# A change to a kernel

A Trainium2 kernel in Tile. Each change is traced through the code before it is run; then its result is given, and at the end why.

## The inputs

From the reference program:

~~~python
D_MODEL = 1024
BATCH = 1
SEQ = 256
DEPTH = 2
GRID_W = 64
ROPE_THETA = 10000.0
EPS = 1e-6
Q_BLOCK = 128
MLA_HEADS = 8
MLA_Q_LORA = 256
MLA_KV_LORA = 128
MLA_NOPE = 64
MLA_ROPE = 32
MLA_V = 64
MLA_QK = MLA_NOPE + MLA_ROPE
GQA_HEADS = 8
GQA_KV_HEADS = 2
GQA_HEAD_DIM = 64
POOL_WINDOWS = (2, 4, 8, 16)
POOL_GROUPS = 4
POOL_GROUP = 128
POOL_WIDTH = POOL_GROUPS * POOL_GROUP
N_BRANCH = 3
MLA_OUT = MLA_HEADS * MLA_V
GQA_OUT = GQA_HEADS * GQA_HEAD_DIM
D_FF = 2816
CONV_W = 3
IN_SIZES = (MLA_Q_LORA, MLA_KV_LORA, MLA_ROPE,
            GQA_HEADS * GQA_HEAD_DIM, GQA_KV_HEADS * GQA_HEAD_DIM, GQA_KV_HEADS * GQA_HEAD_DIM,
            POOL_WIDTH, N_BRANCH * D_MODEL)
IN_WIDTH = (MLA_Q_LORA + MLA_KV_LORA + MLA_ROPE
            + (GQA_HEADS + 2 * GQA_KV_HEADS) * GQA_HEAD_DIM
            + POOL_WIDTH + N_BRANCH * D_MODEL)
PLE_DIM = 256
HEAD_DIM = 64
DIFF_HEADS = 4
DSA_HEADS = 8
IDX_HEADS = 8
IDX_DIM = 64
TOPK_MAX = 256
N_GROUPS = 4
D_EXPERT = 256
def setup_inputs(seed=0):
    out = dict(first_inputs(seed))
    for name, value in second_inputs(seed + 1).items():
        if name != "x":
            out[name + "_2"] = value
    return out
def setup_inputs(seed=0):
    import zlib
    import numpy as np
    out = dict(_drawn_inputs(seed))
    spreads = {}
    factors = {'mla_q_norm_g': 2.944,
     'mla_q_head_g': 2.921,
     'mla_k_head_g': 2.713,
     'gqa_q_head_g': 3.018,
     'gqa_k_head_g': 2.96,
     'ffn_conv_b': 2.801,
     'diff_subln_g_2': 8.0,
     'ln1_g_2': 2.866,
     'ln1_b_2': 2.937,
     'b_route_group_2': 8.0,
     'b_route_expert_2': 8.0,
     'ln2_g_2': 3.539,
     'ln2_b_2': 3.038}
    for name, (base, spread) in spreads.items():
        noise = np.random.default_rng([zlib.crc32(name.encode()), seed]).standard_normal(out[name].shape)
        drawn = base * np.exp(spread * noise) if base else spread * noise
        out[name] = __import__('jax').numpy.asarray(drawn.astype(out[name].dtype))
    for name, factor in factors.items():
        out[name] = (out[name] * factor).astype(out[name].dtype)
    return out
~~~

## The kernel

This version passes the check below. Parts that the changes do not touch are left out, as marked.

~~~python
import math
from contextlib import ExitStack, nullcontext
import numpy as np
import concourse.bass as bass
import concourse.tile as tile
from concourse import mybir
F32 = mybir.dt.float32
F32R = mybir.dt.float32r
I32 = mybir.dt.int32
AF = mybir.ActivationFunctionType
ALU = mybir.AluOpType
AX = mybir.AxisListType
PSUM = bass.MemoryType.PSUM
P = 128
S = 256
# ... lines 16 to 22 left out
CAP = 32
# ... lines 24 to 27 left out
T_AN, T_FN, T_PS, T_CW, T_CB, T_QN, T_KVN, T_SUB, T_LG, T_LB = 0, 8, 16, 20, 152, 196, 198, 199, 200, 208
# ... lines 29 to 43 left out
class Merge:
# ... lines 45 to 47 left out
    def gate(self, b, cb):
        def f():
            net = self.net
            g = self.g[b, cb] = net.big([P, 4, S], name="gate")
# ... lines 52 to 55 left out
    def add(self, b, cb):
        def f():
# ... lines 58 to 60 left out
            first, last = b == self.order[0], b == self.order[-1]
            if first:
                self.m[cb] = net.big([P, 4, S], name="m")
            if last and self.parts is None:
                self.parts = net.new_h()
            def done(j, ps):
                g = self.g[b, cb][:, 2 * j:2 * j + 2]
                m = self.m[cb][:, 2 * j:2 * j + 2]
                if first:
                    nc.vector.scalar_tensor_tensor(m, g, 1.0, ps, op0=ALU.add, op1=ALU.mult)
                    return
                u = net.t2([P, 2, S])
                nc.vector.scalar_tensor_tensor(u, g, 1.0, ps, op0=ALU.add, op1=ALU.mult)
                nc.gpsimd.tensor_add(m, m, u)
                if last:
# ... lines 76 to 80 left out
class Net:
    def __init__(self, ctx, tc, ins, out, ring=6, hl=4, nb4=13, dbg=None):
        self.tc, self.nc, self.i, self.out, self.dbg = tc, tc.nc, ins, out, dbg or {}
        pool = lambda name, bufs, **k: ctx.enter_context(tc.tile_pool(name=name, bufs=bufs, **k))
        self.cp = pool("cp", 1)
        self.ring = pool("ring", ring)
        self.hl = pool("hl", hl)
        self.b4 = pool("b4", nb4)
# ... lines 89 to 91 left out
        self.acc = pool("acc", 4, space=PSUM)
# ... lines 93 to 99 left out
    def nm(self, s):
        self.n += 1
        return f"{s}_{self.n}"
    def big(self, shape, dt=F32, name="b"):
        return self.b4.tile(shape, dt, tag="b4", name=self.nm(name))
    def tmp(self, tag, shape, dt=F32, bufs=None):
        return self.tp.tile(shape, dt, tag=tag, name=self.nm(tag), **({"bufs": bufs} if bufs else {}))
# ... lines 107 to 112 left out
    def pacc(self):
        return self.acc.tile([P, 512], F32, tag="acc", name=self.nm("acc"))
    def pw(self):
        return self.w.tile([P, 512], F32, tag="w", name=self.nm("w"))
    def load_raw(self, src, shape):
        t = self.ring.tile([P, 2048], F32, tag="ring", name=self.nm("ring"))
# ... lines 119 to 131 left out
        at = (l * cols + c0) * rows + k0 * P * n
# ... lines 133 to 140 left out
    def unit(self, src):
# ... lines 142 to 145 left out
        step = -(-a // -(-a * per // 1024))
        for k in range(0, a, step):
            m = min(step, a - k)
# ... lines 149 to 153 left out
    def mm3(self, out, a, b, start, stop):
        mm = self.nc.tensor.matmul
        mm(out, a[0], b[0], start=start, stop=False)
        mm(out, a[0], b[1], start=False, stop=False)
        mm(out, a[1], b[0], start=False, stop=stop)
# ... lines 159 to 162 left out
    def proj_tok(self, xs, w, nk, c0, n, done):
        acc = [self.pacc() for _ in range(2)]
        step = min(4, nk)
        for k0 in range(0, nk, step):
            u = self.unit((w, k0, step, c0, n))
            for t in range(2):
                for k in range(step):
                    self.mm3(acc[t][:, :n], xs(k0 + k, t), u[k], k0 + k == 0, k0 + k == nk - 1)
        self.flush()
        for t in range(2):
            done(t, acc[t])
    def proj_feat(self, x, w, nk, c0, done):
        n = 2048 // nk
        for c in range(0, 512, n):
            u = self.unit((w, 0, nk, c0 + c, n))
            for j in range(n // 256):
                ps = self.pacc()
# ... lines 180 to 182 left out
    def feat_pair(self, ps, x, u, c, cut=1):
        n = S // cut
        for t in range(cut):
            for f in range(2):
                for k in range(len(u)):
                    wt = [part[:, c + f * P:c + (f + 1) * P] for part in u[k]]
                    self.mm3(ps[:, f * S + t * n:f * S + (t + 1) * n], wt, [v[:, t * n:(t + 1) * n] for v in x(k)],
                             k == 0, k == len(u) - 1)
    def proj_full(self, xs, srcs, nu, done):
        acc = [[self.pacc() for _ in range(2)] for _ in range(2)]
        for i in range(nu - 2):
            self.full_step(acc, xs, srcs, [i], nu)
        self.full_step(acc, xs, srcs, [nu - 2, nu - 1], nu)
        for t in range(2):
            for c in range(2):
                done(t, c, acc[t][c])
    def full_step(self, acc, xs, srcs, steps, nu):
        us = [self.unit(srcs(i)) for i in steps]
        for t in range(2):
            for i, u in zip(steps, us):
                for c in range(2):
                    for k in range(2):
                        wt = [part[:, c * 512:(c + 1) * 512] for part in u[k]]
                        self.mm3(acc[t][c], xs(2 * i + k, t), wt, i == 0 and k == 0, i == nu - 1 and k == 1)
    def to_parts(self, hh, ll, ps, scale=None):
        nc = self.nc
        if scale is None:
# ... lines 210 to 222 left out
    def transpose_x(self, src, gcol=None):
        nc = self.nc
        hh, ll = self.new_h()
        for t in range(2):
            sl = slice(t * P, (t + 1) * P)
            for j in range(2):
                ps = self.pw().rearrange("p (a b) -> p a b", a=4)
# ... lines 230 to 232 left out
                if gcol is None:
# ... lines 234 to 238 left out
    def rms_transpose(self, gcol):
        nc = self.nc
        xn = []
        for t in range(2):
# ... lines 243 to 247 left out
            with self.tc.issue_after(self.last_pow) if t else nullcontext():
                nc.gpsimd.tensor_scalar(rs, ss[:, 0:1], ss[:, 1:2], D * EPS, op0=ALU.add, op1=ALU.add)
            self.last_pow = nc.gpsimd.tensor_tensor(rs, rs, self.half[:, :1], op=ALU.pow).ins
            v = self.big([P, D], name="xn")
# ... lines 252 to 278 left out
    def softmax_T(self, lq, rk, scale, mask=None):
        nc = self.nc
        ps = self.pw()
        nk = [P, S] if mask is not None else [S, S]
# ... lines 283 to 289 left out
        if mask is None:
# ... lines 291 to 293 left out
        else:
            src = self.t2([P, 512])
            for t in range(2):
                sl = slice(off[t], off[t] + nk[t])
                nc.vector.tensor_tensor_reduce(src[:, sl], ps[:, sl], mask[:, sl], 1.0, -3e38, ALU.add, ALU.max,
                                               mx[:, t:t + 1])
            nc.vector.tensor_scalar(nm, mx, -scale, None, op0=ALU.mult)
        for t in range(2):
            sl = slice(off[t], off[t] + nk[t])
            sc = scale if mask is not None else scale[:, t:t + 1]
# ... lines 304 to 312 left out
    def probs_T(self, pr, causal):
        nc = self.nc
        ps = self.pw()
# ... lines 316 to 328 left out
    def rsqrt(self, dst, src, eps):
        nc = self.nc
        nc.gpsimd.tensor_scalar(dst, src, eps, None, op0=ALU.add)
# ... lines 332 to 338 left out
    def pair_out(self, pts, vs, causal, hh, ll):
        nc = self.nc
        ps = self.pw()
# ... lines 342 to 350 left out
    def weave(*gens):
        seqs = [list(g) for g in gens]
        order = sorted(((i + 0.5) / len(s), n, i) for n, s in enumerate(seqs) for i in range(len(s)))
        for _, n, i in order:
            seqs[n][i]()
    def first_layer(self, l):
# ... lines 357 to 371 left out
        with self.tc.issue_after(self.last_pow):
# ... lines 373 to 380 left out
        def rope(dst, src, tab, t, nh, half, bt, add):
# ... lines 382 to 386 left out
            add(dst, dst, bt)
# ... lines 388 to 390 left out
        pq, pkv = self.pw(), self.pw()
# ... lines 392 to 410 left out
        cH = self.big([P, 3, S], F32R, "cH")
        cL = self.big([P, 3, S], F32R, "cL")
# ... lines 413 to 418 left out
        gqT = self.big([P, 4, S], name="gqT")
# ... lines 420 to 426 left out
        def gqa_q(t, ps):
# ... lines 428 to 438 left out
            def f():
                tr = self.pw()
# ... lines 441 to 444 left out
        def gqa_kv(t, ps):
# ... lines 446 to 455 left out
            def f():
                tr = self.pw()
# ... lines 458 to 464 left out
        qT = [self.big([96, 4, S], name="qT") for _ in range(2)]
        kT = [self.big([96, 4, S], name="kT") for _ in range(2)]
        vm = self.big([P, 2, 8, 64], name="vm")
        def head_T(dst, src, t):
            def f():
                tr = self.pw()
# ... lines 471 to 484 left out
        def kv_half(t, hf, ps):
# ... lines 486 to 490 left out
            nc.vector.tensor_scalar(s4, s4, ss[:, t, 2:3], 96 * EPS, op0=ALU.add, op1=ALU.add)
# ... lines 492 to 497 left out
        def up(w, nk, k0, n, fn):
            u = self.unit((w, 0, nk, 0, 2 * n))
            acc = {}
            for t in range(2):
                for hf in range(2):
                    ps = acc[t, hf] = self.pacc()
# ... lines 504 to 507 left out
            for (t, hf), ps in acc.items():
# ... lines 509 to 511 left out
        pa = self.big([P, 4, 272], name="pa")
# ... lines 513 to 518 left out
        def pool_branch():
            po.extend(self.big([P, 4, S], F32R, "po") for _ in range(2))
            pb = self.big([P, 4, 272], name="pb")
            pc = self.big([P, 3, 272], name="pc")
            add = nc.gpsimd.tensor_add
            add(pb[:, :, 1:272], pa[:, :, 0:271], pa[:, :, 1:272])
            add(pc[:, :, 2:271], pb[:, 1:, 1:270], pb[:, 1:, 3:272])
            add(pb[:, 2:, 4:269], pc[:, 1:, 2:267], pc[:, 1:, 6:271])
            add(pc[:, 2:, 8:265], pb[:, 3:, 4:261], pb[:, 3:, 12:269])
# ... lines 528 to 534 left out
            for j in range(2):
                ps = self.pw()
# ... lines 537 to 565 left out
        def alloc(parts, name):
            return lambda: parts.extend(self.big([P, 4, S], F32R, name) for _ in range(2))
# ... lines 568 to 573 left out
        self.weave([alloc(og, "og")] + [gqa_head(h) for h in range(8)],
                   [mg.gate(2, 1), pool_branch, mg.gate(1, 0), mg.add(2, 0), mg.add(2, 1)])
        self.weave([alloc(om, "om")] + [mla_head(h) for h in range(8)],
                   [mg.gate(1, 1), mg.add(1, 0), mg.add(1, 1), mg.gate(0, 0), mg.gate(0, 1)])
        mg.add(0, 0)()
        mg.add(0, 1)()
# ... lines 580 to 584 left out
    def residual(self, mh, ml, w, alpha):
        nc = self.nc
        def done(t, cb, ps):
            xv = self.x[:, t, cb * 512:(cb + 1) * 512]
            if alpha is None:
                nc.vector.tensor_add(xv, xv, ps)
            else:
                nc.vector.scalar_tensor_tensor(xv, xv, alpha, ps, op0=ALU.mult, op1=ALU.add)
        self.proj_full(lambda k, t: (mh[:, k, t * P:(t + 1) * P], ml[:, k, t * P:(t + 1) * P]),
                       lambda u: (w, 2 * u, 2, 0, D), 4, done)
    def ffn(self, l):
# ... lines 596 to 601 left out
        acc = [[self.pacc() for _ in range(2)] for _ in range(2)]
        parts = {}
        def up(j):
            ps = []
            for g in range(2):
                u = self.unit((w_up, 0, 8, g * DFF + j * 256, 256))
                ps.append(self.pw())
                self.feat_pair(ps[g], lambda k: (hh[:, k], ll[:, k]), u, 0)
            cv = [self.t2([P, 2, S]) for _ in range(2)]
            for g in range(2):
# ... lines 612 to 616 left out
                for f in range(2):
                    o, u = cv[g][:, f], ps[g][:, f * S:(f + 1) * S]
                    nc.vector.scalar_tensor_tensor(o[:, 1:], u[:, :S - 1], tap(0, f), o[:, 1:], op0=ALU.mult, op1=ALU.add)
                    nc.vector.scalar_tensor_tensor(o[:, :S - 1], u[:, 1:], tap(2, f), o[:, :S - 1], op0=ALU.mult,
                                                   op1=ALU.add)
            nc.scalar.activation(cv[0], cv[0], AF.Silu)
            nc.gpsimd.tensor_mul(cv[0], cv[0], cv[1])
            a = self.big([P, 2, 2, S], F32R, "a")
            nc.scalar.copy(a[:, 0], cv[0])
            self.mark = nc.vector.tensor_sub(a[:, 1], cv[0], a[:, 0].bitcast(F32)).ins
            parts[j] = a
        def down(*js):
# ... lines 629 to 631 left out
            self.full_step(acc, xs, lambda j: (w_dn, 2 * j, 2, 0, D), js, nb)
        for j in range(nb):
            up(j)
            if 0 < j < nb - 1:
                down(j - 1)
        down(nb - 2, nb - 1)
        for t in range(2):
            for cb in range(2):
                xv = self.x[:, t, cb * 512:(cb + 1) * 512]
                nc.vector.tensor_add(xv, xv, acc[t][cb])
# ... lines 642 to 648 left out
    def rotations(self):
# ... lines 650 to 653 left out
        with self.tc.issue_after(self.mark):
# ... lines 655 to 659 left out
        nc.vector.tensor_scalar(k, a, 1 / (2 * math.pi), magic, op0=ALU.mult, op1=ALU.add)
        nc.vector.tensor_scalar(k, k, -magic, None, op0=ALU.add)
        c1 = 6.28125
        c2 = float(np.float32(2 * math.pi - c1).view(np.int32) & ~0xFFF)
        c2 = float(np.array(int(c2), np.int32).view(np.float32))
        c3 = 2 * math.pi - c1 - c2
        for cc in (c1, c2, c3):
            nc.vector.scalar_tensor_tensor(a, k, -cc, a, op0=ALU.mult, op1=ALU.add)
# ... lines 668 to 670 left out
        nc.vector.tensor_scalar(b, b, -1.0, math.pi / 2, op0=ALU.mult, op1=ALU.add)
# ... lines 672 to 677 left out
        with self.tc.issue_after(self.last_pow):
# ... lines 679 to 681 left out
    def second_layer(self, l, out=None):
# ... lines 683 to 700 left out
        nc.gpsimd.tensor_scalar(nlam, nlam, -lam_init, None, op0=ALU.add)
# ... lines 702 to 709 left out
        iq = [self.big([P, 10, 64], name="iq") for _ in range(2)]
        iw = self.tmp("iw", [P, 2, 8], bufs=1)
        iqT = self.big([P, 4, S], name="iqT")
# ... lines 713 to 715 left out
        def idx_b(t, ps):
# ... lines 717 to 719 left out
            def f():
                tr, tk = self.pw(), self.pw()
# ... lines 722 to 731 left out
        def idx_scores(t):
            def f():
                n = P * (t + 1)
                sc = score[:, sls[t]]
                for j in range(4):
                    b, hs = 64 * (j % 2), (2 * (j // 2), 2 * (j // 2) + 1)
                    ps = self.pw()[:, :2 * n]
# ... lines 739 to 743 left out
                    for m, h in enumerate(hs):
                        nc.vector.scalar_tensor_tensor(sc, r[:, m * n:(m + 1) * n],
                                                       iw[:, t, 2 * h + j % 2:2 * h + j % 2 + 1],
                                                       cm[:, sls[t]] if j + m == 0 else sc, op0=ALU.mult, op1=ALU.add)
# ... lines 748 to 760 left out
        def heads_T(name, c0):
            dst = self.big([P, 4, S], name=name)
            def done(t, ps):
# ... lines 764 to 766 left out
                def f():
                    tr = self.pw()
# ... lines 769 to 774 left out
        def values(name, c0):
            dst = self.big([P, 2, 512], name=name)
# ... lines 777 to 787 left out
        def alloc(parts, name):
            return lambda: parts.extend(self.big([P, 4, S], F32R, name) for _ in range(2))
        def diff_head(h):
            def f():
# ... lines 792 to 800 left out
                for t in range(2):
                    nc.vector.scalar_tensor_tensor(pr[0][:, sls[t]], pr[1][:, sls[t]], r[:, t:t + 1], pr[0][:, sls[t]],
                                                   op0=ALU.mult, op1=ALU.add)
                pt = self.probs_T(pr[0], True)
                ps = self.pw()
                vv = lambda k: T["dv"][:, k, h * P:(h + 1) * P]
                nc.tensor.matmul(ps[:, :P], pt[:, :P], vv(0), start=True, stop=True)
                nc.tensor.matmul(ps[:, P:S], pt[:, P:S], vv(0), start=True, stop=False)
                nc.tensor.matmul(ps[:, P:S], pt[:, S:S + P], vv(1), start=False, stop=True)
                ss = self.tmp("dss", [P, 2], bufs=2)
                rs = self.tmp("drs", [P, 2], bufs=2)
                o = self.t2([P, S])
                for t in range(2):
                    nc.scalar.activation(o[:, t * P:(t + 1) * P], ps[:, t * P:(t + 1) * P], AF.Square,
                                         accum_out=ss[:, t:t + 1])
                nc.vector.scalar_tensor_tensor(rs, su[0], 128 * LN_EPS, su[0], op0=ALU.mult, op1=ALU.mult)
                nc.vector.tensor_add(ss, ss, rs)
                nc.gpsimd.tensor_tensor(rs, ss, self.half[:, :2], op=ALU.pow)
                for t in range(2):
                    nc.vector.tensor_scalar(o[:, t * P:(t + 1) * P], ps[:, t * P:(t + 1) * P], rs[:, t:t + 1], None,
                                            op0=ALU.mult)
                tr = self.pw()
                for t in range(2):
                    nc.tensor.transpose(tr[:, t * P:(t + 1) * P], o[:, t * P:(t + 1) * P], self.ident)
                self.to_parts(ya[0][:, h], ya[1][:, h], tr[:, :S], self.gsub[:, l])
            return f
        def dsa_head(h):
            def f():
                b, j = 64 * (h % 2), h // 2
                pr, su = self.softmax_T(lambda t: T["sq"][b:b + 64, j, t * P:(t + 1) * P],
                                        lambda n: T["sk"][b:b + 64, j, :n], 0.125, mb)
                self.normalise(pr, su, True)
                self.pts[h % 2] = self.probs_T(pr, True)
                if h % 2:
                    self.pair_out(self.pts, [lambda k, n=n: T["sv"][:, k, 64 * n:64 * n + 64] for n in (h - 1, h)],
                                  True, yb[0][:, j], yb[1][:, j])
            return f
        mg = Merge(self, xf, w_in, 3656, [(("w_branch_diff_2", l), ya), (("w_branch_dsa_2", l), yb)], (0, 1))
        self.weave([alloc(ya, "ya")] + [diff_head(h) for h in range(4)] + [topk(1)],
                   [late(heads_T, "sq", 1536), late(heads_T, "sk", 2048), late(values, "sv", 2560), mg.gate(0, 0)])
        self.weave([alloc(yb, "yb")] + [dsa_head(h) for h in range(8)],
                   [mg.gate(0, 1), mg.add(0, 0), mg.add(0, 1), mg.gate(1, 0), mg.gate(1, 1)])
        mg.add(1, 0)()
        mg.add(1, 1)()
        w_out = ("w_out_2", l)
        self.load_ahead([(w_out, k, 2, 0, D) for k in range(0, 8, 2)])
        self.early, self.slot = [], 0
        self.early = [self.weights(src) for src in [self.gate_embed(l)[:, 2 * n * D:2 * (n + 1) * D] for n in range(2)]
                      + [self.expert("gate", l, 0)]]
        self.residual(*mg.parts, w_out, ALPHA)
        self.dump("sr", l, self.x)
        nxt = [(("w_in_2", l + 1), k0, 4, c0, n) for c0, n in ((3072, 320), (3392, 264), (0, 512)) for k0 in (0, 4)][:5]
        self.experts(l, rows, lambda: self.load_ahead(nxt) if l + 1 < DEPTH else None)
        self.layer_norm(l, out)
    def norm_rows(self):
        r = self.ln_rows = self.cp.tile([8 * DEPTH, 512], F32, name="ln_rows")
# ... lines 857 to 864 stand in the diff
        return ps
    def moments(self, t):
        nc = self.nc
        st = self.tmp("st", [P, 2, 6], bufs=2)
        mv = self.tmp("mv", [P, 2], bufs=2)
        rs = self.tmp("lrs", [P, 1], bufs=2)
        for n in range(2):
            nc.vector.bn_stats(st[:, n], self.x[:, t, n * 512:(n + 1) * 512])
        nc.vector.bn_aggr(mv, st.rearrange("p a b -> p (a b)"))
        self.rsqrt(rs, mv[:, 1:2], LN_EPS)
# ... lines 875 to 881 stand in the diff
                sl = slice(h * 512, (h + 1) * 512)
                x = self.x[:, t, sl]
                nc.vector.scalar_tensor_tensor(x, x, mu, gb[h], op0=ALU.subtract, op1=ALU.mult)
                nc.vector.scalar_tensor_tensor(x, x, rs, gb[2 + h], op0=ALU.mult, op1=ALU.add)
                if out is not None:
                    nc.sync.dma_start(out[0, t * P:(t + 1) * P, sl], x)
    def experts(self, l, rows, ahead):
        nc, i = self.nc, self.i
        c = self.c
        v3 = lambda ap, a: ap.rearrange("p (a b) -> p a b", a=a)
        ft = self.ft[:, l]
        gain = lambda k: (ft[:, T_LG + k:T_LG + k + 1], ft[:, T_LB + k:T_LB + k + 1])
        wr = self.t2([P, 8, 64])
        nc.sync.dma_start(wr, i["wr"][l].rearrange("(p c) f -> p c f", p=P))
        z = [self.big([P, 8, P], name="z") for _ in range(2)]
        xr = [self.big([P, 4, S], name="xr") for _ in range(2)]
        lg, pick, m8, wk = (self.small([P, 2, 64])[:, :, :40] for _ in range(4))
        nc.gpsimd.memset(lg[:, :, 32:40], NEG)
        nc.gpsimd.memset(pick, 3e38)
        le = lg[:, :, :32].rearrange("p t (g e) -> p t g e", g=4)
        row = lambda a, t, g: a[:, t, 8 * g:8 * g + 8]
        e8, el, sel, w2 = (self.tmp(n, [P, 2, 8], bufs=1) for n in ("re8", "rel", "rsel", "rw2"))
        oh = self.tmp("roh", [P, 2, 4], bufs=1)
        sm, den = (self.tmp(n, [P, 2], bufs=1) for n in ("rsm", "rden"))
        pr4 = self.small([P, 2, 4, 8])
        nmx = self.tmp("rnm", [P, 2, 2], bufs=1)
        mask, place, cnt, comb = (self.small([P, 2, 32]) for _ in range(4))
        oneh = [self.big([P, 32, CAP], name="oneh") for _ in range(2)]
        for t in range(2):
            mu, rs = self.moments(t)
            xv = self.x[:, t].rearrange("q (p c) -> q c p", c=8)
            for n in range(2):
                nc.vector.tensor_scalar(z[t][:, 4 * n:4 * n + 4], xv[:, 4 * n:4 * n + 4], mu, rs, op0=ALU.subtract,
                                        op1=ALU.mult)
        turned, logits = [None, None], []
        for t in range(2):
            sl = slice(t * P, (t + 1) * P)
            for j in range(2):
                ps = self.pw()
                for a in range(4):
                    turned[t] = nc.tensor.transpose(ps[:, a * P:(a + 1) * P], z[t][:, 4 * j + a], self.ident).ins
                for a in range(4):
                    self.affine(j, xr[j][:, a, sl], ps[:, a * P:(a + 1) * P], *gain(4 * j + a))
        for t in range(2):
            sl = slice(t * P, (t + 1) * P)
            ps = self.pw()
            for k in range(8):
                nc.tensor.matmul(ps[:, :64], xr[k // 4][:, k % 4, sl], wr[:, k], start=k == 0, stop=k == 7)
            logits.append(ps)
        masked = None
        for t in range(2):
            with self.tc.issue_after(masked) if t else nullcontext():
                nc.vector.tensor_add(lg[:, t, :36], logits[t][:, :36], rows[:, R_BR:R_BR + 36])
            for g in (4, 0, 1, 2, 3):
                nc.vector.max(row(m8, t, g), row(lg, t, g))
            nc.vector.tensor_copy(pick[:, t, 32:33], m8[:, t, 32:33])
            nc.vector.tensor_copy(v3(pick[:, t, :32], 4)[:, :, :2], v3(m8[:, t, :32], 4)[:, :, :2])
            for g in (4, 0, 1, 2, 3):
                nc.vector.match_replace(out=row(wk, t, g), in_to_replace=row(pick, t, g), in_values=row(lg, t, g),
                                        imm_value=-3e38)
                if g == 4:
                    nc.vector.tensor_scalar(oh[:, t], wk[:, t, 32:36], -2e38, None, op0=ALU.is_lt)
            masked = nc.vector.scalar_tensor_tensor(v3(mask[:, t], 4), v3(wk[:, t, :32], 4), -2e38,
                                                    oh[:, t, :, None].to_broadcast([P, 4, 8]), op0=ALU.is_lt,
                                                    op1=ALU.mult).ins
        for t in range(2):
            masked = nc.vector.tensor_scalar(place[:, t], mask[:, t], -1e4, 1e4, op0=ALU.mult, op1=ALU.add).ins
        for t in range(2):
            ps = self.pw()
            nc.tensor.matmul(ps[:, :32], c[:, C_TRI:C_TRI + P], mask[:, t], start=True, stop=True)
            self.counted = nc.tensor.matmul(ps[:, 32:64], self.ones, mask[:, t], start=True, stop=True).ins
            if t:
                nc.vector.tensor_add(place[:, 1], place[:, 1], cnt[:, 0])
            with self.tc.issue_after(masked):
                nc.vector.tensor_add(place[:, t], place[:, t], ps[:, :32])
            nc.vector.tensor_copy(cnt[:, t], ps[:, 32:64])
            placed = self.one_hot(oneh[t], place[:, t], 0, 4)
        with self.tc.issue_after(placed):
            for t in range(2):
                placed = self.one_hot(oneh[t], place[:, t], 4, 32)
        ohb = oh[:, :, :, None].to_broadcast([P, 2, 4, 8])
        nc.vector.tensor_mul(pr4, le, ohb)
        nc.vector.reduce_sum(el, pr4.rearrange("p t g e -> p t e g"), axis=AX.X)
        nc.vector.reduce_sum(sel, mask.rearrange("p t (g e) -> p t e g", g=4), axis=AX.X)
        nc.vector.reduce_max(nmx[:, 1], el, axis=AX.X)
        nc.gpsimd.tensor_scalar(nmx[:, 0], m8[:, :, 32], -1.0, None, op0=ALU.mult)
        nc.gpsimd.tensor_scalar(nmx[:, 1], nmx[:, 1], -1.0, None, op0=ALU.mult)
        for t in range(2):
            nc.scalar.activation(e8[:, t, :4], lg[:, t, 32:36], AF.Exp, bias=nmx[:, 0, t:t + 1], accum_out=sm[:, t:t + 1])
            nc.scalar.activation(e8[:, t], el[:, t], AF.Exp, bias=nmx[:, 1, t:t + 1])
        nc.gpsimd.tensor_mul(w2, sel, e8)
        nc.vector.reduce_sum(den, w2, axis=AX.X)
        nc.vector.tensor_mul(den, den, sm)
        nc.vector.reciprocal(den, den)
        nc.gpsimd.tensor_mul(w2, w2, den[:, :, None].to_broadcast([P, 2, 8]))
        for t in range(2):
            nc.gpsimd.tensor_mul(v3(comb[:, t], 4), oh[:, t, :, None].to_broadcast([P, 4, 8]),
                                 w2[:, t, None, :].to_broadcast([P, 4, 8]))
        nc.gpsimd.tensor_add(cnt[:, 0], cnt[:, 0], cnt[:, 1])
        mx = self.tmp("emx", [P, 1], bufs=1)
        nc.vector.reduce_max(mx, cnt[:, 0], axis=AX.X)
        over = self.tmp("over", [P, 7], bufs=1)
        nc.vector.tensor_scalar(over, c[:, C_THR:C_THR + 7], mx, None, op0=ALU.is_lt)
        nc.vector.reduce_sum(mx, over, axis=AX.X)
        more = self.tmp("more", [P, 1], I32, bufs=1)
        nc.vector.tensor_copy(more, mx)
        def keep(after):
            for h in range(2):
                with self.tc.issue_after(after):
                    g1, b1 = (self.spread(l, 0, r, h) for r in range(2))
                for t in range(2):
                    x = self.x[:, t, h * 512:(h + 1) * 512]
# ... lines 994 to 1009 stand in the diff
        else:
            self.last_affine = self.nc.vector.tensor_scalar(dst, src, scale, offset, op0=ALU.mult, op1=ALU.add).ins
    def one_hot(self, out, place, a=0, b=32):
        n = b - a
        return self.nc.vector.tensor_tensor(out[:, a:b], self.c[:, None, C_IOTA:C_IOTA + CAP].to_broadcast([P, n, CAP]),
                                            place[:, a:b, None].to_broadcast([P, n, CAP]), op=ALU.is_equal).ins
    def weights(self, src, bare=False):
        if self.early:
            return self.early.pop(0)
        n = self.slot if self.slot < 3 else (self.slot - 3) % (self.n_ring + self.n_hl + 2) + 3
        self.slot += 1
        if n < 2:
            parts = [self.big([P, D], name="we") for _ in range(2)]
        elif n == 2:
            parts = [self.t2([P, 512]) for _ in range(4)]
        elif n < 3 + self.n_ring:
            parts = [self.ring.tile([P, 2 * D], F32, tag="ring", name=self.nm("we"))]
        elif n < 3 + self.n_ring + self.n_hl:
            parts = [self.hl.tile([P, 2 * D], F32, tag="HL", name=self.nm("we"))]
        else:
            parts = [self.xp.tile([P, 2 * D], F32, tag=("hH", "hL")[n - 3 - self.n_ring - self.n_hl], name=self.nm("we"))]
        if bare:
            return parts[0], [parts[0][:, q:q + 512] for q in range(0, 2 * D, 512)]
        return self.quarters(parts, src)
    def spare(self, src, bare=False):
        return self.quarters([self.hl.tile([P, 2 * D], F32, tag="HL", name=self.nm("we"))], src)
    def quarters(self, parts, src):
        out, n = [], 2 * D // len(parts)
        for j, t in enumerate(parts):
            self.nc.sync.dma_start(t, src[:, j * n:(j + 1) * n])
            out += [t[:, q:q + 512] for q in range(0, n, 512)]
        return out
    def expert(self, w, l, e):
# ... lines 1043 to 1053 stand in the diff
                ps = self.pw()
                ks = range(per * j, per * j + per)
                for a, k in enumerate(ks):
                    for t in range(2):
                        mm(ps[:, a * n:(a + 1) * n], z[t][:, k], flat(oneh[t])[:, pair * S + lo:pair * S + lo + n],
                           start=t == 0, stop=t == 1)
                for a, k in enumerate(ks):
# ... lines 1061 to 1079 stand in the diff
                xg = pair_tiles()
                gather(xg, g // 2 + 1, 0, S)
            sil = self.t2([P, S])
            hid = self.t2([P, 2, P])
# ... lines 1084 to 1090 stand in the diff
                nc.tensor.transpose(tr[:, j * P:(j + 1) * P], hid[:, j], self.ident)
            for t in range(2):
                nc.tensor.transpose(tr[:, S + t * P:S + (t + 1) * P], flat(oneh[t])[:, g * P:(g + 1) * P], self.ident)
            hs = self.t2([P, 512])
            self.evac(hs, tr)
            ps = self.pw()
            for t in range(2):
                mm(ps[:, :4], flat(oneh[t])[:, g * P:(g + 1) * P], comb[:, t, 4 * g:4 * g + 4], start=t == 0, stop=t == 1)
            own = self.tmp("own", [P, 4], bufs=2)
# ... lines 1100 to 1108 stand in the diff
                        nc.sync.dma_start(v.rearrange("p (c f) -> p c f", c=2)[:, :, n * 512:(n + 1) * 512],
                                          src[:, :, n * 512:(n + 1) * 512])
                wd = [q for _, q in wd]
            y = self.big([P, D], name="y")
            def down(n):
                pd = self.pw()
                sl = slice(n * 512, (n + 1) * 512)
                for j in range(2):
                    for e in range(4):
                        mm(pd[32 * e:32 * e + 32], hs[:, j * P + 32 * e:j * P + 32 * e + 32], wd[e][2 * j + n],
                           start=j == 0, stop=j == 1, tile_position=(0, 32 * e))
                if n == 0:
                    nc.scalar.activation(y[:, sl], pd, AF.Identity, scale=sw)
                else:
                    nc.vector.tensor_scalar(y[:, sl], pd, sw, None, op0=ALU.mult)
            def scatter(t, n):
                sl = slice(n * 512, (n + 1) * 512)
                pb = self.pw()
# ... lines 1127 to 1133 stand in the diff
                for t in range(2):
                    scatter(t, 1)
            else:
                down(1)
# ... lines 1138 to 1155 stand in the diff
            x0(0, 0)
            x0(0, 1, (0,))
        with self.tc.issue_after(self.counted):
            x0(0, 1, (1,))
        after = yield
        for t, ks in ((0, (2, 3)), (1, range(4))):
            with self.tc.issue_after(after):
                for k in ks:
                    x0(t, k)
            after = yield
        for n in range(2, 4):
            w = self.weights(src[:, 2 * n * D:2 * (n + 1) * D])
            for k in range(2 * n, 2 * n + 2):
                for t in range(2):
                    step(t, k, xr[1][:, k % 4], w, k % 2, 7)
            yield
        pT = self.t2([P, 2, S])
        nc.sync.dma_start(pT, i["pT"][l].rearrange("(p c) t -> p c t", p=P))
        tg = [self.big([P, D], name="tg") for _ in range(2)]
        sl = lambda h: slice(h * 512, (h + 1) * 512)
        for t in range(2):
            for h in range(2):
# ... lines 1178 to 1193 stand in the diff
    f = np.float32
    c = np.zeros((P, C_N), f)
    p = np.arange(P)
    c[:, C_ID:C_ID + P] = np.eye(P)
    tri = np.where(p[None, :] <= p[:, None], 0.0, NEG).astype(f)
    c[:, C_CM:C_CM + P] = tri
    c[:, C_CM + 2 * P:C_CM + 3 * P] = tri
    c[:, C_TRI:C_TRI + P] = p[:, None] < p[None, :]
    c[:, C_IOTA:C_IOTA + 32] = np.arange(32)
    c[:, C_OWN:C_OWN + 4] = p[:, None] // CAP == np.arange(4)
    c[:, C_THR:C_THR + 7] = CAP * np.arange(1, 8)
    t = np.arange(S)
    for cc, cs, rot in ((C_CCM, C_SSM, 32), (C_CCG, C_SSG, 64)):
        n = rot // 4
        inv = (f(10000.0) ** (-np.arange(n, dtype=f) / f(n))).astype(f)
        ang = np.concatenate([(t // 64).astype(f)[:, None] * inv, (t % 64).astype(f)[:, None] * inv], -1)
        co, si = np.cos(ang).astype(f), np.sin(ang).astype(f)
        lay = lambda a: a.reshape(2, P, rot).transpose(1, 0, 2).reshape(P, 2 * rot)
        c[:, cc:cc + 2 * rot] = lay(np.concatenate([co, co], -1))
        c[:, cs:cs + 2 * rot] = lay(np.concatenate([-si, si], -1))
    inv = (f(1.0) / f(500000.0) ** (np.arange(0, 16, 2, dtype=f) / f(16))).astype(f)
    c[:, C_INVF:C_INVF + 16] = np.concatenate([inv, inv])
    for g, w in enumerate((2, 4, 8, 16)):
        n = np.clip(t + w - w // 2, 0, S) - np.clip(t - w // 2, 0, S)
        e = (f(w) / n.astype(f)).astype(f)
        c[:, C_EDGE + 16 * g:C_EDGE + 16 * g + 16] = np.concatenate([e[:8], e[-8:]])[None]
    return c
def _blocks(name, w):
    rows, cols = WIDE[name]
    assert w.shape == (DEPTH, rows, cols) and sum(b[1] for b in BLOCKS[name]) == cols
    out = []
    for l in range(DEPTH):
        for c0, n, nk in BLOCKS[name]:
            out.append(w[l, :, c0:c0 + n].reshape(-1, nk, P, n).transpose(0, 2, 1, 3).reshape(-1))
    return np.concatenate(out)
def _arrays(inputs):
    g = {n: np.asarray(v) for n, v in inputs.items()}
    a = {n: g[n] for n in _WEIGHTS + _LN}
    a |= {n: _blocks(n, g[n]) for n in WIDE}
    L = DEPTH
    cols = lambda v: v.reshape(L, -1, P).transpose(0, 2, 1)
    a["ft"] = np.concatenate(
        [cols(g["attn_norm_g"]), cols(g["ffn_norm_g"]), cols(g["pool_scale"]),
         cols(g["ffn_conv_w"].reshape(L, -1)), cols(g["ffn_conv_b"]), cols(g["mla_q_norm_g"]),
         cols(g["mla_kv_norm_g"]), cols(g["diff_subln_g_2"]),
         g["ln1_g_2"].reshape(L, P, 8), g["ln1_b_2"].reshape(L, P, 8)], -1)
    swap = lambda v: np.concatenate([v[:, v.shape[1] // 2:], v[:, :v.shape[1] // 2]], -1)
    qh, kh, gq, gk = g["mla_q_head_g"], g["mla_k_head_g"], g["gqa_q_head_g"], g["gqa_k_head_g"]
    a["rows"] = np.concatenate(
        [qh, swap(qh[:, 64:]), kh, swap(kh[:, 64:]), gq, swap(gq), gk, swap(gk),
         g["diff_lambda_2"].reshape(L, 256), g["b_route_expert_2"], g["b_route_group_2"]], -1)
    a["wr"] = np.concatenate([g["w_route_expert_2"], g["w_route_group_2"],
                              np.zeros((L, D, 28), g["w_route_group_2"].dtype)], -1)
    a["pT"] = g["p_2"][:, 0].transpose(0, 2, 1)
    a["pos"] = g["positions_2"][0].reshape(2, P).T
    a["const"] = _constants()
    return {n: np.ascontiguousarray(v) for n, v in a.items()}
def program(tc, ins, out, dbg=None):
    with ExitStack() as ctx:
        net = Net(ctx, tc, ins, out, dbg=dbg)
# ... lines 1254 to 1260 left out
def kernel(**inputs):
# ... lines 1262 to 1265 left out
    ins = {n: nc.dram_tensor(f"in_{n}", a.shape, mybir.dt.from_np(a.dtype), kind="ExternalInput").ap()
           for n, a in arrays.items()}
    out = nc.dram_tensor("out_x", (1, S, D), F32, kind="ExternalOutput").ap()
    with tile.TileContext(nc) as tc:
        program(tc, ins, out)
    r = run_bass_kernel_spmd(nc, [{f"in_{n}": a for n, a in arrays.items()}], core_ids=[0])
    return r.results[0]["out_x"]
~~~

## The check

Each version is built for the chip and then run in the instruction-level simulator with its race detector on. The run must end, and the outputs must be finite and agree with the reference within bounds. A version can fail by a data race, a semaphore race, a deadlock, NaN or inf, wrong values, a read of memory that it has not written, or a refusal by the build. The simulator fills memory that was never written with NaN and refuses most reads of bytes that still belong to an earlier tile. Tile gives a tile its slot at its first write; tiles of one tag take their slots in the order in which the code first writes them, while other ready work may be reordered; a deadlock over slots is found when the kernel is built.

## Change 1, to the kernel above

~~~diff
--- before.py
+++ after.py
@@ -857,8 +857,8 @@
         for j, n in enumerate(("ln1_g", "ln1_b", "ln2_g", "ln2_b")):
             n_rows = 2 * DEPTH
             self.nc.sync.dma_start(r[j * n_rows:(j + 1) * n_rows], self.i[f"{n}_2"].rearrange("l (a n) -> (l a) n", a=2))
-    def spread(self, l, norm, which, h):
-        ps = self.pw()
+    def spread(self, l, norm, which, h, ps=None):
+        ps = self.pw() if ps is None else ps
         r = (2 * norm + which) * 2 * DEPTH + 2 * l + h
         n = 8 * DEPTH
         self.nc.tensor.matmul(ps, self.ident[:n, r:r + 1].to_broadcast([n, P]), self.ln_rows, start=True, stop=True)
@@ -875,7 +875,7 @@
         return mv[:, 0:1], rs
     def layer_norm(self, l, out=None):
         nc = self.nc
-        gb = [self.spread(l, 1, r // 2, r % 2) for r in range(4)]
+        gb = self.gb
         for t in range(2):
             mu, rs = self.moments(t)
             for h in range(2):
@@ -994,16 +994,17 @@
                     zv = z[t].rearrange("q c p -> q p c")[:, 64 * h:64 * h + 64]
                     nc.vector.scalar_tensor_tensor(v3(x, 64), zv, ALPHA, v3(g1, 64), op0=ALU.mult, op1=ALU.mult)
                     nc.vector.scalar_tensor_tensor(x, b1, ALPHA, x, op0=ALU.mult, op1=ALU.add)
-        self.expert_pass(l, z, oneh, comb, gain, self.weights, keep, self.embed(l, xr, turned[0]))
+        def overflow():
+            n = nc.values_load(more[0:1, 0:1], min_val=0, max_val=7)
+            with self.tc.If(n > 0):
+                with self.tc.For_i(0, n, 1):
+                    nc.vector.tensor_scalar(place, place, -float(CAP), None, op0=ALU.add)
+                    again = [self.big([P, 32, CAP], name="oneh") for _ in range(2)]
+                    for t in range(2):
+                        self.one_hot(again[t], place[:, t])
+                    self.expert_pass(l, z, again, comb, gain, self.spare)
+        self.expert_pass(l, z, oneh, comb, gain, self.weights, (keep, self.embed(l, xr, turned[0]), overflow))
         ahead()
-        n = nc.values_load(more[0:1, 0:1], min_val=0, max_val=7)
-        with self.tc.If(n > 0):
-            with self.tc.For_i(0, n, 1):
-                nc.vector.tensor_scalar(place, place, -float(CAP), None, op0=ALU.add)
-                again = [self.big([P, 32, CAP], name="oneh") for _ in range(2)]
-                for t in range(2):
-                    self.one_hot(again[t], place[:, t])
-                self.expert_pass(l, z, again, comb, gain, self.spare)
     def affine(self, j, dst, src, scale, offset):
         if j % 2 == 0:
             self.nc.scalar.activation(dst, src, AF.Identity, scale=scale, bias=offset)
@@ -1043,11 +1044,12 @@
         return self.i[f"w_exp_{w}_2"][l, e // 8, e % 8].rearrange("(p c) f -> p (c f)", p=P)
     def gate_embed(self, l):
         return self.i["w_ple_gate_2"][l].rearrange("(p c) f -> p (c f)", p=P)
-    def expert_pass(self, l, z, oneh, comb, gain, weights, keep=None, embed=None):
+    def expert_pass(self, l, z, oneh, comb, gain, weights, main=None):
         nc = self.nc
         mm = nc.tensor.matmul
         flat = lambda ap: ap.rearrange("p a b -> p (a b)")
         pair_tiles = lambda: [self.big([P, 4, S], name="xg") for _ in range(2)]
+        keep, embed, overflow = main or (None,) * 3
         def gather(xg, pair, lo, n):
             per = 512 // n
             for j in range(8 // per):
@@ -1061,19 +1063,31 @@
                     self.affine(j, xg[k // 4][:, k % 4, lo:lo + n], ps[:, a * n:(a + 1) * n], *gain(k))
         xg = pair_tiles()
         gather(xg, 0, 0, P)
-        if embed is not None:
+        if main:
             next(embed)
         for g in range(8):
+            final = main and g == 7
+            if final:
+                overflow()
             ps = self.pw()
             h0 = (g % 2) * P
+            last = None
             for m, w in enumerate(("gate", "up")):
+                if final and m:
+                    next(embed)
                 wt = [weights(self.expert(w, l, 4 * g + e)) for e in range(4)]
                 for k in range(8):
                     for e in range(4):
-                        last = mm(ps[32 * e:32 * e + 32, m * S:(m + 1) * S],
-                                  xg[k // 4][:, k % 4, h0 + 32 * e:h0 + 32 * e + 32],
-                                  wt[e][k // 2][:, k % 2 * S:(k % 2 + 1) * S], start=k == 0, stop=k == 7,
-                                  tile_position=(0, 32 * e)).ins
+                        if final and m and k == 0 and e == 3:
+                            last = embed.send(last)
+                        with self.tc.issue_after(last) if final and m and k == 0 and e == 3 else nullcontext():
+                            last = mm(ps[32 * e:32 * e + 32, m * S:(m + 1) * S],
+                                      xg[k // 4][:, k % 4, h0 + 32 * e:h0 + 32 * e + 32],
+                                      wt[e][k // 2][:, k % 2 * S:(k % 2 + 1) * S], start=k == 0, stop=k == 7,
+                                      tile_position=(0, 32 * e)).ins
+            if final:
+                with self.tc.issue_after(last):
+                    self.gb = [self.spread(l, 1, r // 2, r % 2, self.pacc()) for r in range(4)]
             if g == 0:
                 gather(xg, 0, P, P)
             elif g % 2 and g < 7:
@@ -1084,7 +1098,7 @@
             nc.scalar.activation(sil, ps[:, :S], AF.Silu)
             nc.vector.tensor_mul(hid, sil.rearrange("s (p c) -> s c p", c=2),
                                  ps[:, S:].rearrange("s (p c) -> s c p", c=2))
-            if g == 0 and keep is not None:
+            if main and g == 0:
                 keep(last)
             tr = self.pw()
             for j in range(2):
@@ -1100,9 +1114,8 @@
             sw = self.tmp("sw", [P, 1], bufs=2)
             nc.vector.tensor_mul(own, ps[:, :4], self.c[:, C_OWN:C_OWN + 4])
             nc.vector.reduce_sum(sw, own, axis=AX.X)
-            halves = keep is not None and g == 7
-            wd = [weights(self.expert("down", l, 4 * g + e), halves) for e in range(4)]
-            if halves:
+            wd = [weights(self.expert("down", l, 4 * g + e), final) for e in range(4)]
+            if final:
                 for n in range(2):
                     for e, (v, _) in enumerate(wd):
                         src = self.expert("down", l, 4 * g + e).rearrange("p (c f) -> p c f", c=2)
@@ -1127,7 +1140,7 @@
                 mm(pb, hs[:, S + t * P:S + (t + 1) * P], y[:, sl], start=True, stop=True)
                 nc.vector.tensor_add(self.x[:, t, sl], self.x[:, t, sl], pb)
             down(0)
-            if halves:
+            if final:
                 for t in range(2):
                     scatter(t, 0)
                 down(1)
@@ -1138,18 +1151,16 @@
                 for t in range(2):
                     for n in range(2):
                         scatter(t, n)
-            if embed is not None:
-                try:
-                    embed.send(last)
-                except StopIteration:
-                    embed = None
+            if main and g < 5:
+                embed.send(last)
     def embed(self, l, xr, turned):
         nc, i = self.nc, self.i
         src = self.gate_embed(l)
         acc = {(t, h): self.pacc() for t in range(2) for h in range(2)}
         def step(t, n, lhs, w, a, last, hs=(0, 1)):
             for h in hs:
-                nc.tensor.matmul(acc[t, h], lhs[:, t * P:(t + 1) * P], w[2 * a + h], start=n == 0, stop=n == last)
+                m = nc.tensor.matmul(acc[t, h], lhs[:, t * P:(t + 1) * P], w[2 * a + h], start=n == 0, stop=n == last)
+            return m.ins
         w = [self.weights(src[:, 2 * n * D:2 * (n + 1) * D]) for n in range(2)]
         x0 = lambda t, k, hs=(0, 1): step(t, k, xr[0][:, k], w[k // 2], k % 2, 7, hs)
         with self.tc.issue_after(turned):
@@ -1178,16 +1189,20 @@
                 v = tg[t][:, sl(h)]
                 nc.scalar.activation(v, acc[t, h], AF.Tanh, scale=0.5)
                 nc.gpsimd.tensor_scalar(v, v, 0.5, 0.5, op0=ALU.mult, op1=ALU.add)
+        yield
         w = self.weights(i["w_ple_2"][l].rearrange("(p c) f -> p (c f)", p=P))
+        after = yield
         acc = {(t, h): self.pacc() for t in range(2) for h in range(2)}
-        for k in range(2):
-            for t in range(2):
-                step(t, k, pT[:, k], w, k, 1)
+        with self.tc.issue_after(after):
+            for k in range(2):
+                for t in range(2):
+                    last = step(t, k, pT[:, k], w, k, 1)
         for t in range(2):
             for h in range(2):
                 v, x = tg[t][:, sl(h)], self.x[:, t, sl(h)]
                 nc.vector.tensor_mul(v, v, acc[t, h])
                 nc.gpsimd.tensor_add(x, x, v)
+        yield last
 _WEIGHTS = ["x", "pool_w", "w_exp_gate_2", "w_exp_up_2", "w_exp_down_2", "w_ple_2", "w_ple_gate_2"]
 _LN = ["ln1_g_2", "ln1_b_2", "ln2_g_2", "ln2_b_2"]
 def _constants():
~~~

### Trace

1. The diff, hunk by hunk.
- `spread`: takes an optional `ps`; otherwise a `w` bank as before.
- `layer_norm`: reads `self.gb` instead of making four spreads in `pw()` banks.
- `experts`: the `If`/`For_i` block becomes closure `overflow`; a tuple `(keep, embed generator, overflow)` goes to `expert_pass`; `ahead()` now follows everything.
- `expert_pass` head: `main` unpacked; `next(embed)` only with `main`.
- Group loop: at g=7 `overflow()` runs first; `next(embed)` before the "up" weights; `embed.send(last)` before the fourth "up" matmul of k=0; four `spread` calls into `pacc()` banks (tag `acc`, 4 slots) after the last matmul.
- `keep` condition, `final` for `halves`, and sends limited to g<5.
- `embed`: `step` returns `m.ins`; a bare `yield` before the `w_ple` weight, `after = yield` after it, `yield last` at the end.

2. Generator count: does each send meet the right yield? `next` stops at the first `after = yield` (Y1). The send at g=0 runs t=0 to Y2, g=1 runs t=1 to Y3, g=2 and g=3 run n=2 and n=3 to Y4 and Y5, and g=4 runs `pT`, `tg`, the tanh and stops at the bare `yield` (Y6). That is five sends, matching `if main and g < 5`. At g=7, m=1, `next(embed)` runs the `w_ple` load and stops at `after = yield` (Y7). `embed.send(last)` runs the final matmuls and returns at `yield last`. No StopIteration arises, and `after` at Y7 is the e=2, k=0 matmul rather than None.

3. Names. `last = None` is set per group and replaced by the m=0 matmuls before any use. Inside `step`, `last` is its own parameter, so the generator's `last` does not disturb `stop=n==last`; the loop passes 1. `m` is always bound because `hs` has at least one entry. In the nested pass `main` is None, `(None,) * 3` unpacks, `final` is None, and `self.spare(src, None)` ignores it. `self.gb` is written in the g=7 body, which always runs under `main`, before `self.layer_norm(l, out)`.

4. PSUM `acc` slots: is there a cycle? Embed's first four tiles end with the tanh reads issued at g=4. Embed's second four take those slots at g=7. The four `spread` tiles need the second four released, which happens at `nc.vector.tensor_mul(v, v, acc[t, h])`. Those multiplies need `tg`, finished by GpSimd from g=4 work, and the embed matmuls, which stand earlier on TensorE. Nothing they need follows the spreads. The edge `issue_after(last)` points to the final "up" matmul, also earlier. The `gb` tiles end in `layer_norm`; `ahead` receives only loads, and in the printed code the next `pacc` use comes after `layer_norm`. The chain runs one way.

5. Accumulation bits. Embed's and spread's matmuls go into banks other than `ps`. The Trainium skill says that a starting matmul clears the written bits of its bank on the quadrants it touches. Within `ps`, quadrant e's "up" start at k=0 comes after the gate sums in that quadrant have ended, and delaying e=3 behind embed changes nothing there. Each of embed's second four banks holds one group: k=0 start, k=1 stop. Each spread is a single 512-column fp32 start/stop matmul, exactly one bank.

6. `gb` order and operands. `self.spread(l, 1, r // 2, r % 2, ...)` keeps the former order, so `gb[h]` is gain and `gb[2 + h]` is offset. Each vector instruction takes one PSUM tensor with `x` in SBUF, legal for VectorE. `ln_rows` is already read by `keep` at g=0, so it is written before g=7.

7. Overflow moved before g=7: does it destroy something that g=7 needs? It changes `place`, but the main `oneh` tiles were formed from `place` earlier and only `again` is formed from it now. `more` is written before the call. The main `xg` for g=6,7 was gathered at g=5, under `elif g % 2 and g < 7`. The nested call makes its own local `xg`, `last` and `ps`. `z` and `comb` are only read in the printed lines. `self.x` receives additions in another order; `keep` wrote its base at g=0, ahead of all of them. Values agree up to rounding.

8. `b4` slots in the loop, 13 in all. Live across it: `z` 2, `oneh` 2, main `xg` 2, `tg` 2, making 8. `xr` ends at the g=3 send, and the four early weight tiles are consumed early. The loop adds `again` 2, `xg` 2 and `y` 1, reaching 13 exactly. Does the pair change at odd g need 15? The new `pair_tiles()` is first written after the old pair's matmuls in the code; those depend only on weights and the old pair, so the old slots free first. The previous `y` frees through its scatters, again earlier work. It fits with no slack, and `y` of the next group follows the prior one's scatters.

9. `t2` slots: `pT` now lives from g=4 through the overflow to g=7. The pool's size is left out. A bound exists, though: the third early weight takes four `t2` tiles, held until g=0 (its slot is 2), while `wr` needs a fifth for routing that precedes g=0. So at least five exist. In a group the needs are `sil`, `hid`, `hs` and `pT`, four at most.

10. Weight slots. Before the overflow, every weight of g≤6 is consumed by earlier matmuls, and `early` is empty, so `spare` finds its four HL slots releasable. After it, the order is gate 4, ple 1, up 4, down 4 over the 12 rotating slots from `ring`, `hl` and the two `xp` tags. Down's last tile waits for an old gate tile, consumed by matmuls that need neither ple nor down. Ple is consumed at k=0 of "up", needing only three up weights first. No waiting loop appears.

11. The scheduling edges. `after`, the embed result and `last` in the g=7 body are all TensorE instructions outside the `If` and after it, so no edge crosses the block. `self.counted` is used only in embed's first segment, before the block. The edges e=2 → embed → e=3 → ... → spread follow code order, without a cycle. Semaphores for data are generated by Tile from the recorded accesses.

12. Weighing. No fault emerged from the generator counts, names, banks or values. The riskiest new access is the overflow body's `b4` use with `tg` and `xg` held across it: exactly 13 of 13, closed by the old pair's matmuls preceding `xg = pair_tiles()` in code order. Residual doubt lies in slot handling around the `If` and in left-out lines. The forecast is that the version passes.

Verdict before the run: it passes the check (chance of passing: 82 in 100).

### Result

The version deadlocked.

~~~text
DeadlockException: Deadlock detected!
Tile oneh_1847_12321 (needed by I-12307, BassTileConditionalBlock from kernel.py::999) is waiting for a slot of tag 'b4' of pool 'b4' (bufs=13); only 8 of that tag's slots are held (by oneh_1603_10955, oneh_1604_10956, tg_1785_11973, tg_1786_11974, xg_1796_12064, xg_1797_12065, z_1582_10932, z_1583_10933), but this control-flow block can't start until as many are free as its body uses.
Tile we_2117_13721 (needed by I-13725, InstDMACopy from kernel.py::1122) is waiting for a slot of tag 'ring' of pool 'ring' (bufs=6); all of that tag's slots are held by we_2090_13590, we_2091_13592, we_2092_13594, we_2093_13596, we_2094_13630, we_2116_13720.
If the tiles on a line above must be live at the same time, raise bufs= for their tag or give some of them another tag.
  line 1284, in kernel: with tile.TileContext(nc) as tc:
~~~

## Trying a fix

The first line says that the conditional block, waiting on `oneh_1847_12321`, cannot start: 8 of 13 `b4` slots are held, and its body uses more than the 5 free. The holders are main `oneh`, `tg`, main `xg` and `z`, two each. The new `overflow()` at g == 7 sets this off: `oneh`, `tg` and `xg` have their last uses in group 7, behind the block. Step 8 reached exactly five by assuming slot reuse inside the body, while the block reserves its whole need before starting. The second line's six held `ring` slots block the down copy of group 7, likely a consequence. With the body, the tags and `bufs=13` as they are, the repair must let those six tiles end first. Calling `overflow` after `expert_pass` and `ahead()` leaves only `z`, as before the change, without guessing the body's count; deferring `tg` frees only two.

~~~diff
--- before.py
+++ after.py
@@ -1004,6 +1004,7 @@
                         self.one_hot(again[t], place[:, t])
                     self.expert_pass(l, z, again, comb, gain, self.spare)
-        self.expert_pass(l, z, oneh, comb, gain, self.weights, (keep, self.embed(l, xr, turned[0]), overflow))
+        self.expert_pass(l, z, oneh, comb, gain, self.weights, (keep, self.embed(l, xr, turned[0])))
         ahead()
+        overflow()
     def affine(self, j, dst, src, scale, offset):
         if j % 2 == 0:
@@ -1050,5 +1051,5 @@
         flat = lambda ap: ap.rearrange("p a b -> p (a b)")
         pair_tiles = lambda: [self.big([P, 4, S], name="xg") for _ in range(2)]
-        keep, embed, overflow = main or (None,) * 3
+        keep, embed = main or (None,) * 2
         def gather(xg, pair, lo, n):
             per = 512 // n
@@ -1068,6 +1069,4 @@
         for g in range(8):
             final = main and g == 7
-            if final:
-                overflow()
             ps = self.pw()
             h0 = (g % 2) * P
~~~

With the block last, `oneh`, `tg` and `xg` can all be released before it, so eleven `b4` slots can be free, as in the passing kernel. The late embed tail and the early spreads stay. The four `gb` tiles now live across the block in `acc`, a tag its body never uses. The remaining risk is a second fault that the first hid, in the `acc` handover or the weight slots of group 7; both chains run forward in code order, so passing is likely. Chance of passing: 86 in 100.

The patched version passed the check.

The run confirms that the patch cures the fault for the check; the patched version was not run on a chip. It gives up part of the change: the overflow block again follows group 7 and `ahead()`. The late embedding tail and the early `gb` spreads stay. The run shows neither how many `b4` slots the body uses nor whether the second line was a consequence, and it tested no hunk alone. Nor does it show that all six tiles had to end before the block, as the try said: it shows only that the block starts when they can.

## Why change 1 failed

Group 7 likely cannot pass the waiting block to free those slots: both write `w` tiles through `self.pw()`, and one tag's tiles are first written in code order. Before the change, the `If` stood after `expert_pass` and `ahead()`, when the main pass had already been issued.

On a chip. The build stops while the instructions are being ordered, so no program exists and nothing reaches a chip.

The trace in hindsight. Step 8 reached the right place and counted the held tiles correctly. It then wrote "It fits with no slack", as if the body could take slots one at a time and reuse the old pair's, as straight-line code may. It did not ask what an `If` needs before it starts. Tile schedules it as a discrete unit, and in the body the loop creates a second `pair_tiles()` while the first exists, plus a `y` per group, so that count was only a floor.

Step 10's "No waiting loop appears" holds for the weight slots among themselves, but it left out the block: the gate and "up" weights of group 7 are released by matmuls writing `ps`, a `w` tile that comes in code order after the block's own. Step 11 checked the explicit edges and missed that order, and step 12 rested the pass on step 8. The printed `if final:` with `overflow()` directly before `ps = self.pw()`, and `xg`, `oneh` and `tg` all read afterwards, showed the hazard.

To carry over. When a conditional block is moved to before the last use of live tiles, do not reckon its body's need by its tightest reuse: the block can't start until enough slots are free. Check too whether the instructions that would free those tiles write a tag that the body also writes.
